# A change to a kernel

A Trainium2 kernel in Tile for eight cores. Each change is traced through the code before it is run; then its result is given, and at the end why.

## The inputs

From the reference program:

~~~python
D_MODEL = 1024
BATCH = 1
SEQ = 512
DEPTH = 1
MEM_LEN = 256
MOBA_HEADS = 8
MOBA_HEAD_DIM = 64
MOBA_BLOCK = 256
MOBA_TOPK = 3
FOX_HEADS = 8
FOX_HEAD_DIM = 64
MEM_HEADS = 4
MEM_HEAD_DIM = 128
Q_BLOCK = 128
ROPE_THETA = 500000.0
ROPE_FRACTION_DIV = 4
N_BRANCHES = 3
D_FF = ((-((-8 * D_MODEL) // 3)) + 255) // 256 * 256
NORM_EPS = 1e-6
MOBA_WIDTH = MOBA_HEADS * MOBA_HEAD_DIM
FOX_WIDTH = FOX_HEADS * FOX_HEAD_DIM
MEM_WIDTH = MEM_HEADS * MEM_HEAD_DIM
IN_SIZES = (MOBA_WIDTH,) * 3 + (FOX_WIDTH,) * 3 + (FOX_HEADS, MEM_WIDTH) + (D_MODEL,) * N_BRANCHES
D_IN = sum(IN_SIZES)
kernel_name = "hybrid_moba_fox_memory_layer"
_drawn_inputs = setup_float32
def setup_float32(seed: int = 0) -> dict:
    key = jax.random.key(0)
    ks = jax.random.split(key, 24)
    L = DEPTH
    def normal(k, shape, scale):
        return jax.random.normal(k, shape, jnp.float32) * scale
    def gain(k, shape):
        return 1.0 + 0.1 * jax.random.normal(k, shape, jnp.float32)
    return {
        "x": normal(ks[0], (BATCH, SEQ, D_MODEL), 1.0),
        "mem": normal(ks[1], (BATCH, MEM_LEN, D_MODEL), 1.0),
        "g_mix": gain(ks[2], (L, D_MODEL)),
        "w_in": normal(ks[3], (L, D_MODEL, D_IN), D_MODEL ** -0.5),
        "b_forget": 4.0 + 0.5 * jax.random.normal(ks[4], (L, FOX_HEADS), jnp.float32),
        "g_q_moba": gain(ks[5], (L, MOBA_HEAD_DIM)),
        "g_k_moba": gain(ks[6], (L, MOBA_HEAD_DIM)),
        "g_q_fox": gain(ks[7], (L, FOX_HEAD_DIM)),
        "g_k_fox": gain(ks[8], (L, FOX_HEAD_DIM)),
        "g_q_mem": gain(ks[9], (L, MEM_HEAD_DIM)),
        "g_k_mem": gain(ks[10], (L, MEM_HEAD_DIM)),
        "g_mem": gain(ks[11], (L, D_MODEL)),
        "w_mem_kv": normal(ks[12], (L, D_MODEL, 2 * MEM_WIDTH), D_MODEL ** -0.5),
        "w_br_moba": normal(ks[13], (L, MOBA_WIDTH, D_MODEL), MOBA_WIDTH ** -0.5),
        "w_br_fox": normal(ks[14], (L, FOX_WIDTH, D_MODEL), FOX_WIDTH ** -0.5),
        "w_br_mem": normal(ks[15], (L, MEM_WIDTH, D_MODEL), MEM_WIDTH ** -0.5),
        "w_out": normal(ks[16], (L, D_MODEL, D_MODEL), D_MODEL ** -0.5),
        "g_ffn": gain(ks[17], (L, D_MODEL)),
        "w_gate": normal(ks[18], (L, D_MODEL, D_FF), D_MODEL ** -0.5),
        "w_up": normal(ks[19], (L, D_MODEL, D_FF), D_MODEL ** -0.5),
        "w_down": normal(ks[20], (L, D_FF, D_MODEL), D_FF ** -0.5),
    }
def setup_float32(seed=0):
    import zlib
    import numpy as np
    out = dict(_drawn_inputs(seed))
    spreads = {}
    factors = {'g_q_moba': 5.983,
     'g_k_moba': 5.891,
     'g_q_fox': 4.584,
     'g_k_fox': 4.977,
     'g_q_mem': 8.0,
     'g_k_mem': 8.0,
     'g_mem': 6.234}
    for name, (base, spread) in spreads.items():
        noise = np.random.default_rng([zlib.crc32(name.encode()), seed]).standard_normal(out[name].shape)
        drawn = base * np.exp(spread * noise) if base else spread * noise
        out[name] = jnp.asarray(drawn.astype(out[name].dtype))
    for name, factor in factors.items():
        out[name] = (out[name] * factor).astype(out[name].dtype)
    return out
def setup_inputs():
    return {k: jnp.asarray(v).astype(jnp.bfloat16) for k, v in setup_float32(0).items()}
~~~

## The kernel

This version passes the check below.

~~~python
from contextlib import ExitStack
import ml_dtypes
import numpy as np
from concourse import mybir, bass
bf = mybir.dt.bfloat16
f32 = mybir.dt.float32
AF = mybir.ActivationFunctionType
OP = mybir.AluOpType
AX = mybir.AxisListType
G = [list(range(8))]
ALL = ("core_a", "core_b", "hbm")
EPS = 1e-6
def input_shard_spec():
    return {
        "w_br_moba": (None, None, ALL),
        "w_br_fox": (None, None, ALL),
        "w_br_mem": (None, None, ALL),
        "w_out": (None, None, ALL),
        "w_gate": (None, None, ALL),
        "w_up": (None, None, ALL),
        "w_down": (None, ALL, None),
    }
def kernel(tc, ins, outs):
    _body(tc, ins, outs)
def _body(tc, ins, outs):
    nc = tc.nc
    V, S, P, T = nc.vector, nc.scalar, nc.gpsimd, nc.tensor
    x, mem, w = ins["x"], ins["mem"], ins["w_in"]
    out = outs[0]
    S.preload_act_table_set("natural_log_exp_and_others")
    def after(a, *bs):
        for b in bs:
            tc.add_manual_dep(a.ins, b.ins.name, mybir.DependencyInfo(mybir.DependencyClass.NoSync, mybir.DependencyReason.DATA),
                              reason="engine order")
    ii = np.arange(128)
    cb = np.zeros((128, 5, 128), np.float32)
    cb[:, 0] = np.eye(128)
    cb[:, 1] = (ii[:, None] <= ii[None, :]) * -1.0
    cb[:, 2] = -1.0
    cb[:, 3] = (ii[None, :] > ii[:, None]) * -1e30
    cb[:, 4] = 2 * np.eye(128)
    inv = 1.0 / (500000.0 ** (np.arange(8) * 2.0 / 16))
    ang = (np.arange(512)[:, None] * inv[None, :])
    cf = np.zeros((128, 2, 4, 16), np.float32)
    for t in range(4):
        a = ang[t * 128:(t + 1) * 128]
        cf[:, 0, t] = np.concatenate([np.cos(a), np.cos(a)], 1)
        cf[:, 1, t] = np.concatenate([np.sin(a), -np.sin(a)], 1)
    cbd = nc.inline_tensor(cb.reshape(128, 640).astype(ml_dtypes.bfloat16))
    cfd = nc.inline_tensor(cf.reshape(128, 128))
    es = ExitStack()
    sb = es.enter_context(tc.sbuf_pool(name="sb", bufs=1))
    wk = es.enter_context(tc.sbuf_pool(name="wk", bufs=2))
    w1 = es.enter_context(tc.sbuf_pool(name="w1", bufs=1))
    banks = [es.enter_context(tc.psum_pool(name=f"bank{i}", bufs=1)) for i in range(8)]
    def bank(i, shape, dt=f32):
        return banks[i].tile(shape, dt, name=f"b{i}", tag="b")
    yall = [sb.tile([128, 8, 256], bf, name=f"yall{c}") for c in range(2)]
    ycall = sb.tile([128, 8, 256], bf, name="ycall")
    mall = [sb.tile([128, 8, 128], bf, name=f"ma{c}") for c in range(4)]
    x2all = [sb.tile([128, 8, 128], bf, name=f"xa{c}") for c in range(4)]
    drs = [sb.tile([128, 8, 128], bf, name=f"dr{rt}") for rt in range(4)]
    fas = [sb.tile([128, 8, 128], bf, name=f"fa{rt}") for rt in range(4)]
    every = [*yall, ycall, *mall, *x2all, *drs, *fas]
    cc = es.enter_context(tc.collective(replica_groups=G, shared_outs=[e[:] for e in every], sems=len(every)))
    left = list(cc.sems)
    def bcast(dst, src, pat, kind="repeat"):
        r = left.pop(0)
        inc = cc.remote_dma_broadcast_einops(dst, src, remote_sem=r, **{kind: pat})
        cc.wait_inc(r, inc, acquire=[dst])
    idt = sb.tile([128, 128], bf, name="idt")
    S.dma_start(out=idt[:], in_=cbd[:, 0:128])
    cbt = sb.tile([128, 4, 128], bf, name="cbt")
    idb, tri, triones, msk, id2 = idt[:], cbt[:, 0, :], cbt[:, 0:2, :], cbt[:, 2, :], cbt[:, 3, :]
    m1 = cbt[:, 1, :]
    xs = [sb.tile([128, 1024], bf, name=f"xs{t}") for t in range(4)]
    ms = [sb.tile([128, 1024], bf, name=f"ms{t}") for t in range(2)]
    wq = sb.tile([128, 8, 386], bf, name="wq")
    V.memset(wq[:, :, 385:386], 0.0)
    wmk = sb.tile([128, 8, 128], bf, name="wmk")
    wmv = sb.tile([128, 8, 128], bf, name="wmv")
    wc = sb.tile([128, 8, 128], bf, name="wc")
    def cols(src, o, n):
        return src[0, :, bass.ds(o, n)].rearrange("(k p) c -> p k c", p=128)
    def load_x(t):
        nc.sync.dma_start(out=xs[t][:], in_=x[0, 128 * t:128 * t + 128, :])
    def load_m(t):
        nc.sync.dma_start(out=ms[t][:], in_=mem[0, 128 * t:128 * t + 128, :])
    load_x(0)
    load_x(1)
    pid = nc.sync.partition_id()
    pidv = nc.vector.partition_id()
    h2 = pid // 2
    for b in range(2):
        for j in range(3):
            nc.sync.dma_start(out=wq[:, :, (1 - b) * 192 + j * 64:(1 - b) * 192 + j * 64 + 64],
                              in_=cols(w, pid * 64 + (b * 3 + j) * 512, 64))
        if b == 0:
            nc.sync.dma_start(out=wq[:, :, 384:385], in_=cols(w, pid + 3072, 1))
    load_x(2)
    load_x(3)
    bfo = sb.tile([128, 1], bf, name="bfo")
    nc.sync.dma_start(out=bfo[:], in_=ins["b_forget"][0:1, bass.ds(pid, 1)].to_broadcast([128, 1]))
    cft = sb.tile([128, 2, 4, 16], f32, name="cft")
    nc.sync.dma_start(out=cft[:].rearrange("p a b c -> p (a b c)"), in_=cfd[:, :])
    grope = sb.tile([128, 2, 16], bf, name="grope")
    nc.sync.dma_start(out=grope[:, 0, :], in_=ins["g_q_moba"][0:1, 0:16].to_broadcast([128, 16]))
    nc.sync.dma_start(out=grope[:, 1, :], in_=ins["g_k_moba"][0:1, 0:16].to_broadcast([128, 16]))
    gmemb = sb.tile([128, 2, 128], bf, name="gmemb")
    nc.sync.dma_start(out=gmemb[:, 0, :], in_=ins["g_q_mem"][0:1, :].to_broadcast([128, 128]))
    nc.sync.dma_start(out=gmemb[:, 1, :], in_=ins["g_k_mem"][0:1, :].to_broadcast([128, 128]))
    nc.sync.dma_start(out=wmk[:], in_=cols(ins["w_mem_kv"], h2 * 128, 128))
    nc.sync.dma_start(out=cbt[:].rearrange("p a b -> p (a b)"), in_=cbd[:, 128:640])
    load_m(0)
    load_m(1)
    nc.sync.dma_start(out=wc[:], in_=cols(w, h2 * 128 + 3080, 128))
    nc.sync.dma_start(out=wmv[:], in_=cols(ins["w_mem_kv"], h2 * 128 + 512, 128))
    grA = sb.tile([16, 128], bf, name="grA")
    S.dma_start(out=grA[0:8, :], in_=ins["g_mix"][0].rearrange("(k p) -> k p", p=128))
    S.dma_start(out=grA[8:16, :], in_=ins["g_mem"][0].rearrange("(k p) -> k p", p=128))
    grB = sb.tile([10, 128], bf, name="grB")
    P.dma_start(out=grB[0:1, 64:128], in_=ins["g_q_moba"][0:1, :])
    P.dma_start(out=grB[0:1, 0:64], in_=ins["g_q_fox"][0:1, :])
    P.dma_start(out=grB[1:2, 64:128], in_=ins["g_k_moba"][0:1, :])
    P.dma_start(out=grB[1:2, 0:64], in_=ins["g_k_fox"][0:1, :])
    P.dma_start(out=grB[2:10, :], in_=ins["g_ffn"][0].rearrange("(k p) -> k p", p=128))
    wg = sb.tile([128, 8, 384], bf, name="wg")
    for b in range(3):
        nc.sync.dma_start(out=wg[:, :, b * 128:b * 128 + 128],
                          in_=w[0, :, bass.ds(pid * 128 + 3592 + 1024 * b, 128)].rearrange("(k p) c -> p k c", p=128))
    wbr = sb.tile([128, 8, 128], bf, name="wbr")
    nc.sync.dma_start(out=wbr[64:128], in_=ins["w_br_moba"][0].rearrange("(r d) c -> d r c", d=64))
    nc.sync.dma_start(out=wbr[0:64], in_=ins["w_br_fox"][0].rearrange("(r d) c -> d r c", d=64))
    wbc = sb.tile([128, 4, 128], bf, name="wbc")
    nc.sync.dma_start(out=wbc[:], in_=ins["w_br_mem"][0].rearrange("(r d) c -> d r c", d=128))
    xo = sb.tile([128, 4, 128], bf, name="xo")
    nc.sync.dma_start(out=xo[:], in_=x[0, :, bass.ds(pid * 128, 128)].rearrange("(t p) c -> p t c", p=128))
    wo = sb.tile([128, 8, 128], bf, name="wo")
    nc.sync.dma_start(out=wo[:], in_=ins["w_out"][0].rearrange("(r d) c -> d r c", d=128))
    wgu = sb.tile([128, 2, 8, 352], bf, name="wgu")
    nc.sync.dma_start(out=wgu[:, 0], in_=ins["w_gate"][0].rearrange("(k p) c -> p k c", p=128))
    nc.sync.dma_start(out=wgu[:, 1], in_=ins["w_up"][0].rearrange("(k p) c -> p k c", p=128))
    wdn = sb.tile([128, 3, 1024], bf, name="wdn")
    nc.sync.dma_start(out=wdn[:, 0:2, :], in_=ins["w_down"][0, 0:256, :].rearrange("(k p) c -> p k c", p=128))
    nc.sync.dma_start(out=wdn[0:96, 2, :], in_=ins["w_down"][0, 256:352, :])
    with tc.manual_schedule():
        wz = sb.tile([128, 512], bf, name="wz")
        V.memset(wz[:], 0.0)
        ones = sb.tile([128, 1], bf, name="ones")
        V.memset(ones[:], 1.0)
        sel = sb.tile([33, 128], bf, name="sel")
        V.memset(sel[:], 0.0)
        V.memset(sel[0:1, :], 1.0)
        V.memset(sel[32:33, :], 1.0)
        cka = sb.tile([33, 512], bf, name="cka")
        V.memset(cka[:], 0.0)
        halfp = sb.tile([128, 1], f32, name="halfp")
        V.memset(halfp[:], -0.5)
        epst = sb.tile([128, 1], f32, name="epst")
        V.memset(epst[:], EPS)
        one1 = sb.tile([128, 1], f32, name="one1")
        V.memset(one1[:], 1.0)
        def warm(n):
            d = bank(7, [128, 512])
            for _ in range(n):
                T.matmul(d[:], lhsT=wz[:, 0:128], rhs=wz[:], start=True, stop=True)
        warm(9)
        gT = sb.tile([128, 26], f32, name="gT")
        gps = bank(6, [128, 16], bf)
        T.transpose(gps[:], grA[:], idb[0:16, 0:16])
        V.tensor_copy(gT[:, 0:16], gps[:])
        gqk = sb.tile([128, 128], f32, name="gqk")
        ropeC = sb.tile([128, 4, 2, 16], f32, name="ropeC")
        ropeS = sb.tile([128, 4, 2, 16], f32, name="ropeS")
        gqc = sb.tile([128, 1], f32, name="gqc")
        gkc = sb.tile([128, 1], f32, name="gkc")
        stat = sb.tile([128, 8, 3], f32, name="stat")
        xT = sb.tile([128, 4, 8, 128], bf, name="xT")
        mT = sb.tile([128, 2, 8, 128], bf, name="mT")
        def stats(i, src):
            sq = w1.tile([128, 1024], bf, name="sqj")
            S.activation(sq[:], src, AF.Square, accum_out=stat[:, i, 0:1])
        def rstat(i, n):
            V.tensor_scalar(stat[:, i:i + n, 2], stat[:, i:i + n, 0], EPS / 1024, EPS * EPS, OP.mult, OP.add)
            S.activation(stat[:, i:i + n, 1], stat[:, i:i + n, 0], AF.Ln, bias=epst[:], scale=1.0 / 1024)
            S.activation(stat[:, i:i + n, 1], stat[:, i:i + n, 1], AF.Exp, scale=-0.5)
        tps = {}
        def transp(key, src, b):
            tps[key] = tp = bank(b, [128, 8, 128], bf)
            for k in range(8):
                T.transpose(tp[:, k, :], src[:, k * 128:k * 128 + 128], idb)
        qT = [sb.tile([128, 2, 128], bf, name=f"qT{t}") for t in range(2)]
        kT = sb.tile([128, 4, 128], bf, name="kT")
        vv = [sb.tile([128, 2, 64], bf, name=f"vv{t}") for t in range(4)]
        lfh = sb.tile([128, 4], bf, name="lfh")
        lfl = sb.tile([128, 4], bf, name="lfl")
        ymf = [sb.tile([128, 256], bf, name=f"ymf{c}") for c in range(2)]
        def heads(pj):
            return pj[:, 0:384].rearrange("p (b c) -> p b c", b=2)
        class Pair:
            def __init__(self, p):
                self.p = p
                self.pj = [None, None]
            def proj(self, i, ks=range(8)):
                if self.pj[i] is None:
                    self.pj[i] = bank(2 * self.p + i, [128, 512])
                for k in ks:
                    T.matmul(self.pj[i][:, 0:385], lhsT=xT[:, 2 * self.p + i, k, :], rhs=wq[:, k, 0:385],
                             start=(k == 0), stop=(k == 7))
            def norm_sq(self):
                self.sq = w1.tile([128, 2, 4, 64], f32, name="sqq")
                for i in range(2):
                    S.activation(self.sq[:, i].rearrange("p (b s) d -> p b (s d)", b=2), heads(self.pj[i])[:, :, 0:128], AF.Square)
            def norm_ss(self):
                p, pj = self.p, self.pj
                ps = slice(2 * p, 2 * p + 2)
                ss = wk.tile([128, 2, 4], f32, name="ss")
                V.tensor_reduce(ss[:].rearrange("p t a -> p (t a)"), self.sq[:].rearrange("p t a d -> p (t a) d"), axis=AX.X, op=OP.add)
                V.scalar_tensor_tensor(ss[:], ss[:], 1.0 / 64, stat[:, ps, 2].unsqueeze(2).to_broadcast([128, 2, 4]), OP.mult, OP.add)
                self.sc = wk.tile([128, 2, 4], f32, name="sc")
                S.activation(self.sc[:], ss[:], AF.Ln)
                S.activation(self.sc[:], self.sc[:], AF.Exp, scale=-0.5)
            def forget(self):
                p, pj = self.p, self.pj
                ps = slice(2 * p, 2 * p + 2)
                self.z = wk.tile([128, 2], f32, name="z")
                self.fa = wk.tile([128, 2], f32, name="fa")
                for i in range(2):
                    V.scalar_tensor_tensor(self.z[:, i:i + 1], pj[i][:, 384:385], stat[:, 2 * p + i, 1:2], bfo[:], OP.mult, OP.add)
                V.scalar_tensor_tensor(self.fa[:], self.z[:], -1.0, self.z[:], OP.mult, OP.min)
                S.activation(self.fa[:], self.fa[:], AF.Exp)
                S.activation(self.fa[:], self.fa[:], AF.Ln, bias=one1[:])
            def scale(self):
                p, pj, sc = self.p, self.pj, self.sc
                self.qk = qk = wk.tile([128, 2, 2, 2, 64], bf, name="qk")
                for i in range(2):
                    V.tensor_tensor(qk[:, i].rearrange("p s b d -> p b s d"),
                                    heads(pj[i])[:, :, 0:128].rearrange("p b (s d) -> p b s d", s=2),
                                    sc[:, i].rearrange("p (b s) -> p b s", b=2).unsqueeze(3).to_broadcast([128, 2, 2, 64]), OP.mult)
                ra = w1.tile([128, 2, 2, 2, 16], f32, name="ra")
                xr = qk[:, :, :, 1, 0:16]
                V.tensor_tensor(ra[:, 0], xr, ropeC[:, 2 * p:2 * p + 2], OP.mult)
                V.tensor_tensor(ra[:, 1], xr, ropeS[:, 2 * p:2 * p + 2], OP.mult)
                V.tensor_tensor(qk[:, :, :, 1, 0:8], ra[:, 0, :, :, 0:8], ra[:, 1, :, :, 8:16], OP.add)
                V.tensor_tensor(qk[:, :, :, 1, 8:16], ra[:, 0, :, :, 8:16], ra[:, 1, :, :, 0:8], OP.add)
            def lf(self):
                p, fa, z = self.p, self.fa, self.z
                V.scalar_tensor_tensor(fa[:], z[:], 0.0, fa[:], OP.min, OP.subtract)
                V.tensor_copy(lfh[:, 2 * p:2 * p + 2], fa[:])
                V.tensor_tensor(lfl[:, 2 * p:2 * p + 2], fa[:], lfh[:, 2 * p:2 * p + 2], OP.subtract)
            def vals(self):
                for i in range(2):
                    S.activation(vv[2 * self.p + i][:], heads(self.pj[i])[:, :, 128:192], AF.Copy, scale=stat[:, 2 * self.p + i, 1:2])
            def turn(self, bk, bq):
                p, qk = self.p, self.qk
                tk, tq = bank(bk, [128, 2, 128], bf), bank(bq, [128, 2, 128], bf)
                for s, d in ((1, tk), (0, tq)):
                    for i in range(2):
                        T.transpose(d[:, i, :], qk[:, i, s].rearrange("p b d -> p (b d)"), idb)
                V.tensor_scalar(kT[:, 2 * p:2 * p + 2, :], tk[:], gkc[:], None, OP.mult)
                S.activation(qT[p][:], tq[:], AF.Copy, scale=gqc[:])
            def cums(self, b):
                p = self.p
                ck = bank(b, [33, 2, 128])
                n = 0
                for t_ in range(2 * p + 2):
                    for l in (lfh, lfl):
                        lhs = l[:, t_:t_ + 1].to_broadcast([128, 33])
                        if t_ < 2 * p:
                            T.matmul(ck[:], lhsT=lhs, rhs=m1.unsqueeze(1).to_broadcast([128, 2, 128]), start=(n == 0), stop=False)
                        elif t_ == 2 * p:
                            T.matmul(ck[:], lhsT=lhs, rhs=triones, start=(n == 0), stop=False)
                        else:
                            T.matmul(ck[:, 1, :], lhsT=lhs, rhs=tri, start=False, stop=(l is lfl))
                        n += 1
                c0 = slice(256 * p, 256 * p + 256)
                ckf = ck[:].rearrange("p a b -> p (a b)")
                tb = wk.tile([33, 256], bf, name="tb")
                S.copy(tb[32:33], ckf[32:33])
                S.copy(cka[0:1, c0], ckf[0:1])
                V.tensor_tensor(cka[32:33, c0], ckf[32:33], tb[32:33], OP.subtract)
        class Attn:
            def __init__(self, t, *bs):
                self.t, self.n, self.bs = t, 128 * (t + 1), bs
                self.nm = w1.tile([128, 2], f32, name=f"nm{t}")
                self.rs = w1.tile([128, 2], f32, name=f"rs{t}")
                self.pr = sb.tile([128, 2, 128 * (t + 1)], bf, name=f"pr{t}")
                self.s = [None, None]
            def scores(self):
                t, n = self.t, self.n
                self.s = [bank(b, [128, n])[:] for b in self.bs]
                for h in (1, 0):
                    T.matmul(self.s[h], lhsT=qT[t // 2][h * 64:h * 64 + 64, t % 2, :],
                             rhs=kT[h * 64:h * 64 + 64, 0:t + 1, :].rearrange("p a b -> p (a b)"), start=True, stop=False)
                for h in (1, 0):
                    T.matmul(self.s[h][:, n - 128:n], lhsT=idb, rhs=msk, start=False, stop=(h == 1))
                T.matmul(self.s[0], lhsT=sel[:], rhs=cka[:, 0:n], start=False, stop=True)
            def top(self):
                for h in (1, 0):
                    V.tensor_reduce(self.nm[:, h:h + 1], self.s[h], axis=AX.X, op=OP.max, negate=True)
            def exp(self, hs=(1, 0)):
                for h in hs:
                    S.activation(self.pr[:, h, :], self.s[h], AF.Exp, bias=self.nm[:, h:h + 1], accum_out=self.rs[:, h:h + 1])
            def diag(self):
                ri = wk.tile([128, 2], f32, name="ri")
                V.reciprocal(ri[:], self.rs[:])
                self.dg = wk.tile([128, 2, 128], bf, name="dg")
                for h in (1, 0):
                    V.tensor_scalar(self.dg[:, h, :], idb, ri[:, h:h + 1], None, OP.mult)
            def turn(self, b0, b1):
                t = self.t
                self.pts = [wk.tile([128, 4, 128], bf, name=f"pts{h}") for h in range(2)]
                for h, b in ((1, b1), (0, b0)):
                    pt = bank(b, [128, t + 1, 128])
                    for j in range(t + 1):
                        T.matmul(pt[:, j, :], lhsT=self.pr[:, h, j * 128:j * 128 + 128], rhs=self.dg[:, h, :], start=True, stop=True)
                    if h == 0:
                        S.copy(self.pts[h][:, 0:t + 1, :], pt[:])
                    else:
                        V.tensor_copy(self.pts[h][:, 0:t + 1, :], pt[:])
            def pv(self, b):
                t = self.t
                y = bank(b, [128, 128])
                for h in (1, 0):
                    for j in range(t + 1):
                        T.matmul(y[h * 64:h * 64 + 64, :], lhsT=vv[j][:, h, :], rhs=self.pts[h][:, j, :], start=(j == 0), stop=(j == t))
                V.tensor_copy(ymf[t // 2][:, (t % 2) * 128:(t % 2) * 128 + 128], y[:])
        wkl = sb.tile([128, 8, 128], bf, name="wkl")
        wcl = sb.tile([128, 8, 128], bf, name="wcl")
        wkh = sb.tile([128, 8, 128], bf, name="wkh")
        wch = sb.tile([128, 8, 128], bf, name="wch")
        xhT = sb.tile([128, 2, 8, 128], bf, name="xhT")
        ftmp = [sb.tile([128, 8, 128], f32, name=f"ftmp{i}") for i in range(2)]
        def fold1(src, go, tmp):
            P.tensor_tensor(tmp[:], src[:], gT[:, go:go + 8].unsqueeze(2).to_broadcast([128, 8, 128]), OP.mult)
        def fold2(tmp, hi, lo):
            P.tensor_tensor(lo[:], tmp[:], hi[:], OP.subtract)
        def foldhi(src, go, hi, ks, act=False):
            for k in ks:
                if act:
                    S.activation(hi[:, k, :], src[:, k, :], AF.Copy, scale=gT[:, go + k:go + k + 1])
                else:
                    V.tensor_scalar(hi[:, k, :], src[:, k, :], gT[:, go + k:go + k + 1], None, OP.mult)
        hv = pidv % 2
        mv = sb.tile([128, 2, 128], bf, name="mv")
        yc = sb.tile([128, 256], bf, name="yc")
        class Mem:
            def __init__(self):
                self.pj, self.hi, self.lo, self.ss, self.sc, self.th, self.tl = [[None, None] for _ in range(7)]
                for g in range(2):
                    self.hi[g], self.lo[g], self.th[g], self.tl[g] = [sb.tile([128, 2, 128], bf, name=f"hl{n}{g}") for n in "abcd"]
            def proj(self, g, b):
                self.pj[g] = pj = bank(b, [128, 2, 128])
                src, hi, lo = ((mT, wkh, wkl), (xhT, wch, wcl))[g]
                for i in range(2):
                    for k in range(8):
                        T.matmul(pj[:, i, :], lhsT=src[:, i, k, :], rhs=hi[:, k, :], start=(k == 0), stop=False)
                        T.matmul(pj[:, i, :], lhsT=src[:, i, k, :], rhs=lo[:, k, :], start=False, stop=(k == 7))
            def projv(self, b):
                pv = bank(b, [128, 2, 128])
                for i in range(2):
                    for k in range(8):
                        T.matmul(pv[:, i, :], lhsT=mT[:, i, k, :], rhs=wmv[:, k, :], start=(k == 0), stop=(k == 7))
                for i in range(2):
                    S.activation(mv[:, i], pv[:, i], AF.Copy, scale=stat[:, 4 + i, 1:2])
            def norm_sq(self, g):
                self.sq = w1.tile([128, 2, 128], f32, name=f"sqm{g}")
                S.activation(self.sq[:], self.pj[g][:], AF.Square)
            def norm_ss(self, g):
                ss = wk.tile([128, 2], f32, name=f"ssm{g}")
                V.tensor_reduce(ss[:], self.sq[:], axis=AX.X, op=OP.add)
                V.scalar_tensor_tensor(ss[:], ss[:], 1.0 / 128, stat[:, 4 + 2 * g:6 + 2 * g, 2], OP.mult, OP.add)
                self.sc[g] = sc = wk.tile([128, 2], f32, name=f"scm{g}")
                S.activation(sc[:], ss[:], AF.Ln)
                S.activation(sc[:], sc[:], AF.Exp, scale=-0.5)
            def split(self, g):
                pj = self.pj[g]
                if g == 0:
                    kf = w1.tile([128, 2, 128], f32, name="kf")
                    for i in range(2):
                        V.scalar_tensor_tensor(kf[:, i], pj[:, i], self.sc[0][:, i:i + 1], gqk[:], OP.mult, OP.mult)
                    pj = kf
                S.copy(self.hi[g][:], pj[:])
                V.tensor_tensor(self.lo[g][:], pj[:], self.hi[g][:], OP.subtract)
            def turn(self, g, bh, bl):
                th_, tl_ = bank(bh, [128, 2, 128], bf), bank(bl, [128, 2, 128], bf)
                for d, s_ in ((th_, self.hi[g]), (tl_, self.lo[g])):
                    for i in range(2):
                        T.transpose(d[:, i, :], s_[:, i, :], idb)
                S.copy(self.th[g][:], th_[:])
                V.tensor_copy(self.tl[g][:], tl_[:])
            def scores(self, b):
                self.s = s = bank(b, [128, 2, 256])
                (kh, qh), (kl, ql) = self.th, self.tl
                for t in range(2):
                    for n, (q, k) in enumerate(((qh, kh), (qh, kl), (ql, kh))):
                        T.matmul(s[:, t, :], lhsT=q[:, t, :], rhs=k[:].rearrange("p a b -> p (a b)"), start=(n == 0), stop=(n == 2))
            def top(self):
                mx = w1.tile([128, 2], f32, name="mxm")
                V.tensor_reduce(mx[:], self.s[:], axis=AX.X, op=OP.max)
                self.nm = w1.tile([128, 2], f32, name="nmm")
                V.scalar_tensor_tensor(self.nm[:], mx[:], -1.0, self.sc[1][:], OP.mult, OP.mult)
            def exp(self):
                self.pr = w1.tile([128, 2, 256], bf, name="prm")
                self.rs = rs = w1.tile([128, 2], f32, name="rsm")
                for t in range(2):
                    S.activation(self.pr[:, t], self.s[:, t, :], AF.Exp, bias=self.nm[:, t:t + 1], scale=self.sc[1][:, t:t + 1],
                                 accum_out=rs[:, t:t + 1])
            def diag(self):
                ri = wk.tile([128, 2], f32, name="ri")
                V.reciprocal(ri[:], self.rs[:])
                self.dg = w1.tile([128, 2, 128], bf, name="dgm")
                for t in range(2):
                    V.tensor_scalar(self.dg[:, t, :], idb, ri[:, t:t + 1], None, OP.mult)
            def out(self, bt, by):
                pt = bank(bt, [128, 2, 256])
                for t in range(2):
                    for j in range(2):
                        T.matmul(pt[:, j, t * 128:t * 128 + 128], lhsT=self.pr[:, t, j * 128:j * 128 + 128], rhs=self.dg[:, t, :],
                                 start=True, stop=True)
                pts = w1.tile([128, 2, 256], bf, name="ptsm")
                V.tensor_copy(pts[:], pt[:])
                y = bank(by, [128, 256])
                for j in range(2):
                    T.matmul(y[:], lhsT=mv[:, j], rhs=pts[:, j, :], start=(j == 0), stop=(j == 1))
                V.tensor_copy(yc[:], y[:])
        rb = sb.tile([128, 4], bf, name="rb")
        rbc = sb.tile([128, 512], f32, name="rbc")
        th = sb.tile([128, 3, 512], bf, name="th")
        gas = {}
        def rows_r(b):
            V.tensor_copy(rb[:], stat[:, 0:4, 1])
            rbp = bank(b, [128, 512])
            for t in range(4):
                T.matmul(rbp[:, t * 128:t * 128 + 128], lhsT=rb[:, t:t + 1].to_broadcast([128, 128]), rhs=idb, start=True, stop=True)
            V.tensor_copy(rbc[:], rbp[:])
        def fold_wg(b):
            P.tensor_tensor(wg[:, :, b * 128:b * 128 + 128], wg[:, :, b * 128:b * 128 + 128],
                            gT[:, 0:8].unsqueeze(2).to_broadcast([128, 8, 128]), OP.mult)
        def gate(b, bk):
            ga = bank(bk, [128, 512])
            for k in range(8):
                T.matmul(ga[:], lhsT=wg[:, k, b * 128:b * 128 + 128], rhs=xT[:, :, k, :], start=(k == 0), stop=(k == 7))
            gas[b] = gs = w1.tile([128, 512], bf, name=f"gs{b}")
            V.tensor_tensor(gs[:], ga[:], rbc[:], OP.mult)
        def gate_act(b):
            S.activation(th[:, b, :], gas[b][:], AF.Tanh, scale=0.5)
        mms = {}
        def branch(c, b0, b1):
            z = [bank(b0, [128, 256]), bank(b1, [128, 256])]
            for r in range(8):
                for h in range(2):
                    T.matmul(z[h][:], lhsT=wbr[h * 64:h * 64 + 64, r, :], rhs=yall[c][h * 64:h * 64 + 64, r, :],
                             start=(r == 0), stop=(r == 7))
            cs = slice(256 * c, 256 * c + 256)
            mm = [wk.tile([128, 256], bf, name=f"mm{b}") for b in range(3)]
            V.scalar_tensor_tensor(mm[0][:], th[:, 0, cs], 1.0, z[1][:], OP.add, OP.mult)
            V.scalar_tensor_tensor(mm[1][:], th[:, 1, cs], 1.0, z[0][:], OP.add, OP.mult)
            V.tensor_tensor(mm[2][:], mm[0][:], mm[1][:], OP.add)
            mms[c] = mm[2]
        FF = ((0, 128), (128, 128), (256, 96))
        rsl = [slice(rt * 128, rt * 128 + 128) for rt in range(4)]
        st = [dict() for _ in range(4)]
        r2 = [sb.tile([128, 1], f32, name=f"r2{rt}") for rt in range(4)]
        x2o = [sb.tile([128, 128], bf, name=f"x2o{c}") for c in range(4)]
        def merge(rt, b):
            zc = bank(b, [128, 128])
            c, t = rt // 2, rt % 2
            for r in range(4):
                T.matmul(zc[:], lhsT=wbc[:, r, :], rhs=ycall[:, 2 * r + c, t * 128:t * 128 + 128], start=(r == 0), stop=(r == 3))
            m2 = wk.tile([128, 128], bf, name="m2")
            V.scalar_tensor_tensor(m2[:], th[:, 2, rsl[rt]], 1.0, zc[:], OP.add, OP.mult)
            mg = sb.tile([128, 128], bf, name=f"mg{rt}")
            V.tensor_tensor(mg[:], m2[:], mms[c][:, t * 128:t * 128 + 128], OP.add)
            bcast(mall[rt][:], mg[:], "R p f -> S p R f")
        def proj_out(rt, b):
            xp = bank(b, [128, 128])
            T.matmul(xp[:], lhsT=xo[:, rt, :], rhs=id2, start=True, stop=False)
            for r in range(8):
                T.matmul(xp[:], lhsT=wo[:, r, :], rhs=mall[rt][:, r, :], start=False, stop=(r == 7))
            S.activation(x2o[rt][:], xp[:], AF.Copy, scale=0.5)
            bcast(x2all[rt][:], x2o[rt][:], "R p f -> S p R f")
        def sq2(rt):
            st[rt]["sq"] = sq = wk.tile([128, 8, 128], bf, name="sq2")
            V.tensor_tensor(sq[:], x2all[rt][:], x2all[rt][:], OP.mult)
        def sums(rt, b):
            sq = st[rt]["sq"]
            ssp = bank(b, [128, 1])
            for k in range(8):
                T.matmul(ssp[:], lhsT=sq[:, k, :], rhs=ones[:], start=(k == 0), stop=(k == 7))
            rr = r2[rt][:]
            V.tensor_scalar(rr, ssp[:], 1.0 / 1024, EPS, OP.mult, OP.add)
            P.tensor_tensor(rr, rr, halfp[:], OP.pow)
        def up(rt, i, b):
            st[rt][i] = gu = bank(b, [128, 352])
            for k in range(8):
                T.matmul(gu[:], lhsT=x2all[rt][:, k, :], rhs=wgu[:, i, k, :], start=(k == 0), stop=(k == 7))
        def silu(rt):
            st[rt]["sg"] = sg = wk.tile([128, 352], bf, name="sg")
            S.activation(sg[:], st[rt][0][:], AF.Silu, scale=r2[rt][:])
        def mul(rt):
            st[rt]["act"] = act = wk.tile([128, 352], bf, name="act")
            V.scalar_tensor_tensor(act[:], st[rt][1][:], r2[rt][:], st[rt]["sg"][:], OP.mult, OP.mult)
        def turn(rt, b):
            act = st[rt]["act"]
            ta = bank(b, [128, 3, 128], bf)
            for i, (o, n) in enumerate(FF):
                T.transpose(ta[0:n, i, :], act[:, o:o + n], idb)
            st[rt]["aT"] = aT = wk.tile([128, 3, 128], bf, name="aT")
            S.copy(aT[:, 0:2, :], ta[:, 0:2, :])
            S.copy(aT[0:96, 2, :], ta[0:96, 2, :])
        def down(rt, b0, b1):
            aT = st[rt]["aT"]
            db = wk.tile([128, 8, 128], bf, name="db")
            for hh, b in ((0, b0), (1, b1)):
                dn = bank(b, [128, 512])
                for i, (o, n) in enumerate(FF):
                    T.matmul(dn[:], lhsT=aT[0:n, i, :], rhs=wdn[0:n, i, hh * 512:hh * 512 + 512], start=(i == 0), stop=(i == 2))
                half = db[:, 4 * hh:4 * hh + 4, :].rearrange("p a b -> p (a b)")
                if hh == 0:
                    S.copy(half, dn[:])
                else:
                    V.tensor_copy(half, dn[:])
            bcast(drs[rt][:], db[:], "R p S f -> S p R f", "rearrange")
        def fin(rt, b):
            fo = bank(b, [128, 128])
            T.matmul(fo[:], lhsT=x2o[rt][:], rhs=idb, start=True, stop=False)
            for r in range(8):
                T.matmul(fo[:], lhsT=idb, rhs=drs[rt][:, r, :], start=False, stop=(r == 7))
            fs = wk.tile([128, 128], bf, name="fs")
            V.tensor_copy(fs[:], fo[:])
            bcast(fas[rt][:], fs[:], "R p f -> S p R f")
            nc.sync.dma_start(out=out[0, rt * 128:rt * 128 + 128, :], in_=fas[rt][:].rearrange("p a b -> p (a b)"))
        transp("x0", xs[0], 4)
        V.tensor_copy(xT[:, 0], tps["x0"][:])
        stats(0, xs[0][:])
        transp("x1", xs[1], 5)
        V.tensor_copy(xT[:, 1], tps["x1"][:])
        stats(1, xs[1][:])
        rstat(0, 2)
        warm(14)
        gps2 = bank(6, [128, 10], bf)
        T.transpose(gps2[:], grB[:], idb[0:10, 0:10])
        V.tensor_copy(gT[:, 16:26], gps2[:])
        V.tensor_scalar(gqc[:], gT[:, 16:17], 0.125, None, OP.mult)
        V.memset(gqc[64:80, :], 0.125)
        V.tensor_copy(gkc[:], gT[:, 17:18])
        V.memset(gkc[64:80, :], 1.0)
        for k in range(8):
            V.tensor_scalar(wq[:, k, :], wq[:, k, :], gT[:, k:k + 1], None, OP.mult)
        pa, pb = Pair(0), Pair(1)
        pa.proj(0)
        stats(2, xs[2][:])
        transp("x2", xs[2], 4)
        V.tensor_copy(xT[:, 2], tps["x2"][:])
        stats(3, xs[3][:])
        pa.proj(1)
        transp("x3", xs[3], 5)
        for i in range(2):
            for tab, k in ((ropeC, 0), (ropeS, 1)):
                P.tensor_tensor(tab[:, :, i, :], cft[:, k, :, :], grope[:, i, :].unsqueeze(1).to_broadcast([128, 4, 16]), OP.mult)
        P.tensor_tensor(gqk[:], gmemb[:, 0, :], gmemb[:, 1, :], OP.mult)
        P.tensor_scalar(gqk[:], gqk[:], 128 ** -0.5, None, OP.mult)
        foldhi(wmk, 8, wkh, range(8))
        fold1(wmk, 8, ftmp[0])
        fold2(ftmp[0], wkh, wkl)
        pa.norm_sq()
        S.copy(xT[:, 3], tps["x3"][:])
        rstat(2, 2)
        pb.proj(0)
        pa.norm_ss()
        pa.forget()
        stats(4, ms[0][:])
        pb.proj(1)
        pa.scale()
        pa.lf()
        pa.vals()
        stats(5, ms[1][:])
        pa.turn(4, 5)
        pb.norm_sq()
        transp("m0", ms[0], 6)
        transp("m1", ms[1], 7)
        pb.norm_ss()
        pb.forget()
        S.copy(mT[:, 0], tps["m0"][:])
        pa.cums(0)
        pb.scale()
        V.tensor_copy(mT[:, 1], tps["m1"][:])
        fold1(wc, 0, ftmp[1])
        foldhi(wc, 0, wch, range(8))
        fold2(ftmp[1], wch, wcl)
        m = Mem()
        m.proj(0, 1)
        V.tensor_copy(xhT[:], xT[:, bass.ds(hv * 2, 2)])
        rstat(4, 2)
        V.tensor_copy(stat[:, 6:8, :], stat[:, bass.ds(hv * 2, 2), :])
        pb.lf()
        pb.vals()
        pb.turn(4, 5)
        pb.cums(2)
        m.norm_sq(0)
        m.norm_ss(0)
        m.proj(1, 3)
        m.split(0)
        a0, a1, a2, a3 = Attn(0, 0, 1), Attn(1, 6, 7), Attn(2, 2, 4), Attn(3, 5, 7)
        a2.scores()
        a2.top()
        m.turn(0, 0, 1)
        S.copy(m.hi[1][:], m.pj[1][:])
        V.tensor_tensor(m.lo[1][:], m.pj[1][:], m.hi[1][:], OP.subtract)
        a3.scores()
        m.norm_sq(1)
        a2.exp()
        m.turn(1, 0, 1)
        m.norm_ss(1)
        a3.top()
        m.scores(6)
        m.top()
        a3.exp()
        m.exp()
        m.diag()
        fold1(wmv, 8, wmv)
        m.projv(3)
        m.out(2, 4)
        bcast(ycall[:], yc[:], "R p f -> S p R f")
        a0.scores()
        a0.top()
        a0.exp()
        a1.scores()
        a1.top()
        a1.exp()
        S.preload_act_table_set("silu_and_others")
        a0.diag()
        a0.turn(2, 3)
        a1.diag()
        a0.pv(4)
        a1.turn(0, 1)
        a1.pv(5)
        bcast(yall[0][:], ymf[0][:], "R p f -> S p R f")
        for b in range(3):
            fold_wg(b)
        a2.diag()
        a2.turn(6, 5)
        rows_r(1)
        a3.diag()
        a2.pv(7)
        a3.turn(0, 2)
        gate(0, 3)
        a3.pv(6)
        bcast(yall[1][:], ymf[1][:], "R p f -> S p R f")
        gate_act(0)
        gate(1, 4)
        gate_act(1)
        gate(2, 5)
        gate_act(2)
        for k in range(8):
            P.tensor_scalar(wgu[:, 0, k, :], wgu[:, 0, k, :], gT[:, 18 + k:19 + k], None, OP.mult)
        for k in range(8):
            V.tensor_scalar(wgu[:, 1, k, :], wgu[:, 1, k, :], gT[:, 18 + k:19 + k], None, OP.mult)
        branch(0, 0, 1)
        merge(0, 2)
        merge(1, 3)
        branch(1, 4, 5)
        merge(2, 6)
        merge(3, 7)
        proj_out(0, 0)
        proj_out(1, 1)
        proj_out(2, 2)
        proj_out(3, 3)
        sq2(0)
        up(0, 0, 4)
        sums(0, 6)
        up(0, 1, 5)
        silu(0)
        mul(0)
        sq2(1)
        up(1, 0, 0)
        sums(1, 7)
        up(1, 1, 1)
        silu(1)
        mul(1)
        turn(0, 2)
        sq2(2)
        up(2, 0, 4)
        sums(2, 6)
        up(2, 1, 5)
        silu(2)
        mul(2)
        turn(1, 3)
        down(0, 0, 1)
        sq2(3)
        up(3, 0, 2)
        sums(3, 7)
        up(3, 1, 3)
        silu(3)
        mul(3)
        down(1, 4, 5)
        turn(2, 6)
        fin(0, 7)
        down(2, 0, 1)
        turn(3, 2)
        fin(1, 3)
        down(3, 4, 5)
        fin(2, 6)
        fin(3, 7)
    es.close()
~~~

## The check

Each version is built for the chip and then run in the instruction-level simulator with its race detector on. The run must end, and the outputs must be finite and agree with the reference within bounds. A version can fail by a data race, a semaphore race, a deadlock, NaN or inf, wrong values, a read of memory that it has not written, or a refusal by the build. The simulator fills memory that was never written with NaN and refuses most reads of bytes that still belong to an earlier tile. Tile gives a tile its slot at its first write; tiles of one tag take their slots in the order in which the code first writes them, while other ready work may be reordered; a deadlock over slots is found when the kernel is built. The race detector takes semaphore waits and drains, with what follows from them, as order. Queue order serves between TensorE's matmuls and transposes, except in the row-tile case below; on another engine it does not order a compute instruction's write after an earlier compute instruction's read, whatever the distance. It also counts as data races, when nothing orders them, two engines on one PSUM bank and 32-partition quadrant, reads included; two matmuls from different row tiles of one tiling mode into one bank and quadrant; and two Pool instructions in which different Q7 cores both read or both write the same 16 partitions, the cores being counted from each operand's start partition. A wait on an engine's compute instruction covers its earlier compute instructions. Most reads of SBUF or PSUM bytes last written under another tensor's name are refused, padding included.

## Change 1, to the kernel above

~~~diff
--- before.py
+++ after.py
@@ -97,23 +97,23 @@
                               in_=cols(w, pid * 64 + (b * 3 + j) * 512, 64))
         if b == 0:
             nc.sync.dma_start(out=wq[:, :, 384:385], in_=cols(w, pid + 3072, 1))
-    load_x(2)
-    load_x(3)
     bfo = sb.tile([128, 1], bf, name="bfo")
     nc.sync.dma_start(out=bfo[:], in_=ins["b_forget"][0:1, bass.ds(pid, 1)].to_broadcast([128, 1]))
+    load_x(2)
     cft = sb.tile([128, 2, 4, 16], f32, name="cft")
     nc.sync.dma_start(out=cft[:].rearrange("p a b c -> p (a b c)"), in_=cfd[:, :])
     grope = sb.tile([128, 2, 16], bf, name="grope")
     nc.sync.dma_start(out=grope[:, 0, :], in_=ins["g_q_moba"][0:1, 0:16].to_broadcast([128, 16]))
     nc.sync.dma_start(out=grope[:, 1, :], in_=ins["g_k_moba"][0:1, 0:16].to_broadcast([128, 16]))
+    load_x(3)
     gmemb = sb.tile([128, 2, 128], bf, name="gmemb")
     nc.sync.dma_start(out=gmemb[:, 0, :], in_=ins["g_q_mem"][0:1, :].to_broadcast([128, 128]))
     nc.sync.dma_start(out=gmemb[:, 1, :], in_=ins["g_k_mem"][0:1, :].to_broadcast([128, 128]))
     nc.sync.dma_start(out=wmk[:], in_=cols(ins["w_mem_kv"], h2 * 128, 128))
     nc.sync.dma_start(out=cbt[:].rearrange("p a b -> p (a b)"), in_=cbd[:, 128:640])
+    nc.sync.dma_start(out=wc[:], in_=cols(w, h2 * 128 + 3080, 128))
     load_m(0)
     load_m(1)
-    nc.sync.dma_start(out=wc[:], in_=cols(w, h2 * 128 + 3080, 128))
     nc.sync.dma_start(out=wmv[:], in_=cols(ins["w_mem_kv"], h2 * 128 + 512, 128))
     grA = sb.tile([16, 128], bf, name="grA")
     S.dma_start(out=grA[0:8, :], in_=ins["g_mix"][0].rearrange("(k p) -> k p", p=128))
@@ -538,10 +538,10 @@
         V.tensor_copy(xT[:, 1], tps["x1"][:])
         stats(1, xs[1][:])
         rstat(0, 2)
-        warm(14)
         gps2 = bank(6, [128, 10], bf)
         T.transpose(gps2[:], grB[:], idb[0:10, 0:10])
         V.tensor_copy(gT[:, 16:26], gps2[:])
+        warm(14)
         V.tensor_scalar(gqc[:], gT[:, 16:17], 0.125, None, OP.mult)
         V.memset(gqc[64:80, :], 0.125)
         V.tensor_copy(gkc[:], gT[:, 17:18])
@@ -566,103 +566,106 @@
         fold2(ftmp[0], wkh, wkl)
         pa.norm_sq()
         S.copy(xT[:, 3], tps["x3"][:])
-        rstat(2, 2)
         pb.proj(0)
         pa.norm_ss()
         pa.forget()
-        stats(4, ms[0][:])
+        rstat(2, 2)
+        foldhi(wc, 0, wch, range(4), True)
+        pa.vals()
         pb.proj(1)
         pa.scale()
         pa.lf()
-        pa.vals()
-        stats(5, ms[1][:])
+        foldhi(wc, 0, wch, range(4, 8))
+        fold1(wc, 0, ftmp[1])
+        fold2(ftmp[1], wch, wcl)
+        fold1(wmv, 8, wmv)
         pa.turn(4, 5)
-        pb.norm_sq()
         transp("m0", ms[0], 6)
         transp("m1", ms[1], 7)
+        pb.norm_sq()
+        S.copy(mT[:, 0], tps["m0"][:])
         pb.norm_ss()
+        V.tensor_copy(mT[:, 1], tps["m1"][:])
         pb.forget()
-        S.copy(mT[:, 0], tps["m0"][:])
         pa.cums(0)
+        a0, a1, a2, a3 = Attn(0, 4, 5), Attn(1, 0, 6), Attn(2, 2, 4), Attn(3, 5, 7)
+        m = Mem()
         pb.scale()
-        V.tensor_copy(mT[:, 1], tps["m1"][:])
-        fold1(wc, 0, ftmp[1])
-        foldhi(wc, 0, wch, range(8))
-        fold2(ftmp[1], wch, wcl)
-        m = Mem()
         m.proj(0, 1)
-        V.tensor_copy(xhT[:], xT[:, bass.ds(hv * 2, 2)])
-        rstat(4, 2)
-        V.tensor_copy(stat[:, 6:8, :], stat[:, bass.ds(hv * 2, 2), :])
-        pb.lf()
         pb.vals()
-        pb.turn(4, 5)
-        pb.cums(2)
-        m.norm_sq(0)
-        m.norm_ss(0)
-        m.proj(1, 3)
-        m.split(0)
-        a0, a1, a2, a3 = Attn(0, 0, 1), Attn(1, 6, 7), Attn(2, 2, 4), Attn(3, 5, 7)
-        a2.scores()
-        a2.top()
-        m.turn(0, 0, 1)
-        S.copy(m.hi[1][:], m.pj[1][:])
-        V.tensor_tensor(m.lo[1][:], m.pj[1][:], m.hi[1][:], OP.subtract)
-        a3.scores()
-        m.norm_sq(1)
-        a2.exp()
-        m.turn(1, 0, 1)
-        m.norm_ss(1)
-        a3.top()
-        m.scores(6)
-        m.top()
-        a3.exp()
-        m.exp()
-        m.diag()
-        fold1(wmv, 8, wmv)
-        m.projv(3)
-        m.out(2, 4)
-        bcast(ycall[:], yc[:], "R p f -> S p R f")
         a0.scores()
         a0.top()
         a0.exp()
+        V.tensor_copy(xhT[:], xT[:, bass.ds(hv * 2, 2)])
+        pb.lf()
         a1.scores()
+        pb.turn(7, 2)
         a1.top()
+        stats(4, ms[0][:])
+        stats(5, ms[1][:])
         a1.exp()
+        m.norm_sq(0)
+        pb.cums(3)
+        m.proj(1, 4)
+        a0.diag()
+        rstat(4, 2)
+        V.tensor_copy(stat[:, 6:8, :], stat[:, bass.ds(hv * 2, 2), :])
+        m.norm_ss(0)
+        a1.diag()
+        m.split(0)
+        S.copy(m.hi[1][:], m.pj[1][:])
+        V.tensor_tensor(m.lo[1][:], m.pj[1][:], m.hi[1][:], OP.subtract)
+        m.norm_sq(1)
+        a0.turn(0, 5)
+        a2.bs = (2, 7)
+        a2.scores()
+        m.turn(0, 1, 6)
+        a2.top()
+        m.turn(1, 3, 4)
+        m.norm_ss(1)
+        a2.exp()
+        a0.pv(0)
+        m.scores(5)
+        m.top()
+        a3.bs = (1, 6)
+        a3.scores()
+        m.exp()
+        a1.turn(3, 4)
+        m.projv(0)
+        m.diag()
+        a3.top()
+        a3.exp()
         S.preload_act_table_set("silu_and_others")
-        a0.diag()
-        a0.turn(2, 3)
-        a1.diag()
-        a0.pv(4)
-        a1.turn(0, 1)
-        a1.pv(5)
+        a1.pv(2)
         bcast(yall[0][:], ymf[0][:], "R p f -> S p R f")
         for b in range(3):
             fold_wg(b)
+        m.out(5, 7)
+        bcast(ycall[:], yc[:], "R p f -> S p R f")
         a2.diag()
-        a2.turn(6, 5)
-        rows_r(1)
+        a2.turn(3, 4)
+        rows_r(0)
         a3.diag()
-        a2.pv(7)
-        a3.turn(0, 2)
-        gate(0, 3)
-        a3.pv(6)
+        a2.pv(2)
+        a3.turn(1, 6)
+        gate(0, 5)
+        a3.pv(7)
         bcast(yall[1][:], ymf[1][:], "R p f -> S p R f")
         gate_act(0)
-        gate(1, 4)
+        gate(1, 0)
         gate_act(1)
-        gate(2, 5)
+        gate(2, 3)
         gate_act(2)
+        branch(0, 1, 2)
+        merge(0, 4)
+        merge(1, 6)
         for k in range(8):
             P.tensor_scalar(wgu[:, 0, k, :], wgu[:, 0, k, :], gT[:, 18 + k:19 + k], None, OP.mult)
+        branch(1, 5, 7)
+        merge(2, 0)
+        merge(3, 3)
         for k in range(8):
             V.tensor_scalar(wgu[:, 1, k, :], wgu[:, 1, k, :], gT[:, 18 + k:19 + k], None, OP.mult)
-        branch(0, 0, 1)
-        merge(0, 2)
-        merge(1, 3)
-        branch(1, 4, 5)
-        merge(2, 6)
-        merge(3, 7)
         proj_out(0, 0)
         proj_out(1, 1)
         proj_out(2, 2)
~~~

### Trace

1. Hunks in order.
 - Hunk 1 reorders input loads on `nc.sync`: `load_x(2)`, `load_x(3)` and the `wc` load. It touches xs2, xs3, wc and ms; no shapes change.
 - Hunk 2 moves `warm(14)` (bank 7) behind the `gps2` transpose (bank 6).
 - Hunk 3 is the bulk. It moves `rstat(2, 2)`, splits `foldhi(wc…)` between ScalarE and VectorE, moves the `fold1(wmv…)` fold, and interleaves a0/a1 with the memory branch. Almost all PSUM banks are renumbered, `a2.bs` and `a3.bs` are reassigned, the broadcasts become yall0, ycall, yall1, and the two `wgu` folds move among `branch`/`merge`. No tile name or size is new.

2. Hunk 1. Each load fills its own `sb` tile once, and no consumer precedes its load in the code. `cols(w, h2 * 128 + 3080, 128)` uses `h2`, which is formed earlier. Nothing else depends on the load order.

3. Hunk 2. PE order becomes x1 transposes, `gps2`, warm. `gps2` needs bank 6 after `V.tensor_copy(gT[:, 0:16], gps[:])`, which is earlier. The warm tile in bank 7 has no reader; its next occupant is m1's transposes, also on PE. `gqc` and `gkc` still follow the write of gT[16:26].

4. Does any read of stat overtake its write? `rstat(2, 2)` now follows `pa.forget()`. `pa.norm_ss` and `pa.forget` use entries 0 and 1 only. `pb.norm_ss` (entries 2:4, column 2), `pb.forget` and `pb.vals` come later. `rstat(4, 2)` follows stats(4) and stats(5). The copy into entries 6:8 reads at hv*2, thus 0:2 or 2:4, with all three columns written. `m.norm_ss(0)` reads 4:6, `m.norm_ss(1)` reads 6:8, and `projv` reads 4 and 5, all afterwards.

5. The split fold. `foldhi(wc, 0, wch, range(4), True)` issues `S.activation(..., AF.Copy, scale=gT[:, go + k:go + k + 1])`, with a per-partition fp32 scale, SBUF to SBUF; this is the affine form the Trainium skill gives for ScalarE. VectorE does k=4..7. All 8 slices of wch exist before `fold2(ftmp[1], wch, wcl)`, which subtracts the hi values actually stored, so hi+lo still rebuilds the product whichever engine rounded. Pool then does wmv in place, full partitions from 0; its reader `projv` is far below.

6. Banks through the first half: can a new tile be written before the old tile's last reader in the code? That could be a slot deadlock.
 - 4 and 5: x2 and x3 are copied, then pa.turn's tk/tq, copied, then a0.s0/s1 (`Attn(0, 4, 5)`).
 - 6 and 7: m0 and m1, each copied before `a0.scores()`; then a1.s1 on 6 and pb's tk on 7.
 - 0: pa.pj0, last read in `pa.scale`; then ck of `pa.cums(0)`, read by two ScalarE copies and one subtract; then a1.s0.
 - 1: pa.pj1, then m.pj0.
 - 2: pb.pj0, read by norm_sq, forget, scale and vals, all above `pb.turn(7, 2)`.
 - 3: pb.pj1 likewise, then ck of `pb.cums(3)`.
 Every handover follows the final reader.

7. Middle section.
 - `m.proj(1, 4)` takes 4 after a0.exp.
 - `a0.turn(0, 5)`: h=1 on 5 after a0.exp, h=0 on 0 after a1.exp.
 - a2 with bs (2,7): tq and tk have both been copied to qT[1] and kT.
 - `m.turn(0, 1, 6)`: 1 after split(0) read pj0; 6 after a1.exp.
 - `m.turn(1, 3, 4)`: 3 after cums copied ck; 4 after hi, lo and norm_sq(1).
 - `a0.pv(0)` follows the h=0 pts copy; `m.scores(5)` follows the h=1 copy.
 - a3 with bs (1,6) follows the th/tl copies of group 0.
 - `a1.turn(3, 4)` follows the th/tl copies of group 1; `m.projv(0)` follows the ymf copy.

8. Last section. `a1.pv(2)` comes after a2.exp; `m.out(5, 7)` after m.exp and a2.exp; `a2.turn(3, 4)` after a1's pts copies; `rows_r(0)` after the mv activations; `a2.pv(2)` after a1's ymf copy; `a3.turn(1, 6)` after a3.exp; `gate(0, 5)` after ptsm; `a3.pv(7)` after yc. Gates 1 and 2 take 0 and 3 after rbc and a2's h=0 copy. `branch(0, 1, 2)`, merges on 4 and 6, `branch(1, 5, 7)`, and merges on 0 and 3 follow a3's pts, a2's y, pts copies, gs0, a3's y, gs1 and gs2. proj_out on 0..3 and up on 4/5 follow their readers. No bank cycle appears.

9. Row tiles and accumulation. In `scores`, h=1 uses rows 64–127 and h=0 rows 0–63, in different banks of each pair: (4,5), (0,6), (2,7), (1,6). z[0]/z[1] are on (1,2) and (5,7). In `m.scores` and `m.proj`, the group for index 0 finishes before the next `start=True` clears the bank's bits. For a handover, the old tile's S or V readers stand between two PE writers, except warm to m1, both full height.

10. Data order. a0 and a1 read kT 0:2, qT[0] and cka 0:256, all from pair a. a2 reads cka 0:384 and kT 0:3 after `pb.cums(3)` and `pb.turn`. `pb.cums` needs lfh/lfl 2:4, written by `pb.lf` above it. `m.proj(1, 4)` reads xhT after its copy, and xT[3] was filled early. `self.sq` in Mem: norm_sq(0), norm_ss(0), norm_sq(1), norm_ss(1), so no overwritten handle. m.top needs sc[1], set by norm_ss(1) above.

11. Rotating slots. `dg` has two: a0, a1, then a2 after a0.turn, a3 after a1.turn. `pts0`/`pts1`: a0, a1, a2 after a0.pv, a3 after a1.pv. `ri` is consumed at once. `sqj` is reused only as scratch. mm tiles get two calls for two slots.

12. Tables. All Ln and Exp calls, including `m.exp()` and `a3.exp()`, precede the preload of `silu_and_others`; later ScalarE work is Copy, Tanh and Silu.

13. Broadcasts. ymf[0] receives a0.pv and a1.pv before yall0 is sent; yc is complete after `m.out`; ymf[1] after a3.pv. `left.pop(0)` gives each of 2+1+16=19 broadcasts its own semaphore of `len(every)`=19, in the same order on every core. The earlier order did not match `every` either, so no pairing by position is implied. The wgu folds precede every `up`.

14. Weighing. No certain or possible fault was found. The riskiest new access is a3's scores on banks 1 and 6 right after m.turn; `S.copy(self.th[g][:], th_[:])` and `V.tensor_copy(self.tl[g][:], tl_[:])` close it as the last readers. The internals of `cc.remote_dma_broadcast_einops` are not printed. The forecast is a pass.

Verdict before the run: it passes the check (chance of passing: 88 in 100).

### Result

The version passed the check.

## Why change 1 passed

A near version read memory that it had not written, or went out of bounds:

~~~text
concourse.bass_interp.WorkerFailure: Worker process crashed during simulation: 1 (exit code 1), 2 (exit code 1), 3 (exit code 1), 4 (exit code 1), 5 (exit code 1), 6 (exit code 1), 7 (exit code 1), 8 (exit code 1)
Worker 1 raised RuntimeError: Attempt to read data for sbuf tensor wch_279 (id: 80) accessed memory that's uninitialized
(The other workers' errors are in this exception's `raised`, and on stderr.)
~~~

From that version to this one:

~~~diff
--- before.py
+++ after.py
@@ -565,7 +565,4 @@
         fold1(wmk, 8, ftmp[0])
         fold2(ftmp[0], wkh, wkl)
-        fold1(wc, 0, ftmp[1])
-        fold2(ftmp[1], wch, wcl)
-        fold1(wmv, 8, wmv)
         pa.norm_sq()
         S.copy(xT[:, 3], tps["x3"][:])
@@ -580,4 +577,7 @@
         pa.lf()
         foldhi(wc, 0, wch, range(4, 8))
+        fold1(wc, 0, ftmp[1])
+        fold2(ftmp[1], wch, wcl)
+        fold1(wmv, 8, wmv)
         pa.turn(4, 5)
         transp("m0", ms[0], 6)
~~~

The place most easily broken is the split of `wch`. Its eight slices are now written in two places: `foldhi(wc, 0, wch, range(4), True)` on ScalarE fills 0 to 3, and `foldhi(wc, 0, wch, range(4, 8))` on VectorE, after `pa.lf()`, fills 4 to 7. `fold2` reads the whole tile: `P.tensor_tensor(lo[:], tmp[:], hi[:], OP.subtract)`.

In this version `fold2(ftmp[1], wch, wcl)` stands after both calls, so all eight slices have a writer earlier in the code and the read depends on each. In the near version the same three Pool lines stood after `fold2(ftmp[0], wkh, wkl)`, ahead of both `foldhi` calls. No earlier writer of `wch` existed for the read to wait on, and the simulator stopped with `wch_279` "uninitialized". The message names the tensor, not the instruction; the moved `fold2` is the only printed reader of `wch` that stands before its writes.

The deciding rule comes from the code together with Tile's dependency tracking: a read waits only for writes traced before it. The check supplies the symptom by treating never-written memory as a fault.

The bank renumbering holds because each new bank tenant is first written after the last reader of the old tenant in the code.

The trace in hindsight. The forecast was right. Step 5 decided it: "All 8 slices of wch exist before `fold2(ftmp[1], wch, wcl)`", which is the order the near version lacked. Steps 6 to 8 close the bank renumbering with the last readers, and a recount finds no handover ahead of its reader. Step 14 names a3's scores on banks 1 and 6 as the riskiest access; that placement is sound, but the near failure lay in the `wch` order, which step 5 had already closed. Step 13 counts 19 broadcasts against 19 entries in `every`: 3 + 16, correct. Step 14's open doubt about the unprinted internals of `cc.remote_dma_broadcast_einops` is settled for the simulator by the pass; on a chip it is not run. Step 9 is incomplete where it names warm to m1 as the only handover without a reader between two PE writers: the tile of `warm(9)` gives bank 7 to that of `warm(14)` in the same way. This is harmless, because both are full height and queue order serves between them.

To carry over. When a fold that fills a tile is split by slices over two engines and its reader moves, check that every slice's write stands before the whole-tile read in the code.
